# A change to a kernel

A Trainium2 kernel in raw Bass. Each change is traced through the code before it is run; then its result is given, and at the end why.

## The inputs

From the reference program:

~~~python
D_MODEL = 1024
BATCH = 1
SEQ = 512
DEPTH = 2
DEC_BATCH = 8
DEC_SEQ = 4
PAST_LEN = 2048
PAGE_SIZE = 128
N_MIXERS = 2
N_NSA = (DEPTH + 1) // 2
N_GDN = DEPTH // 2
MEM_LEN = 256
HEAD_DIM = 64
NSA_HEADS = 12
NSA_KV_HEADS = 2
NSA_GROUP = NSA_HEADS // NSA_KV_HEADS
NSA_WIDTH = NSA_HEADS * HEAD_DIM
NSA_KV_COLS = NSA_KV_HEADS * HEAD_DIM
CMP_STRIDE = 16
CMP_BLOCK = 2 * CMP_STRIDE
CMP_HIDDEN = 128
SLC_BLOCK = 64
SLC_TOPN = 16
WINDOW = 512
SLC_QBLOCK = 64
WIN_QBLOCK = 128
GDN_HEADS = 6
GDN_DK = 128
GDN_DV = 128
GDN_WIDTH = GDN_HEADS * GDN_DV
GDN_CONV = 4
GDN_CONV_CH = 2 * GDN_HEADS * GDN_DK + GDN_HEADS * GDN_DV
GDN_CHUNK = 64
XA_HEADS = 4
XA_DIM = 64
XA_WIDTH = XA_HEADS * XA_DIM
MIX_WIDTH = NSA_WIDTH + XA_WIDTH
NSA_MIX_IN = NSA_WIDTH + 6 * NSA_KV_COLS + 3 * NSA_HEADS
NSA_IN = NSA_MIX_IN + XA_WIDTH
GDN_MIX_IN = GDN_CONV_CH + GDN_WIDTH + 2 * GDN_HEADS
GDN_IN = GDN_MIX_IN + XA_WIDTH
D_FF = 4 * D_MODEL
NORM_EPS = 1e-6
L2_EPS = 1e-6
NEG_INF = -1e30
~~~

The reference program's inputs, by name, type and shape:

~~~text
x_prompt: float32 [1, 512, 1024]
x_sample: float32 [8, 4, 1024]
mem_prompt: float32 [1, 256, 1024]
cache_nsa_kv: float32 [160, 128, 1, 4, 2, 64]
cache_nsa_win: float32 [8, 1, 512, 2, 2, 64]
state_gdn_s: float32 [8, 1, 6, 128, 128]
state_gdn_conv: float32 [8, 1, 3, 2304]
cache_mem_kv: float32 [8, 2, 256, 2, 4, 64]
page_table: int32 [8, 16]
norm_mix_g: float32 [2, 1024]
norm_mem_g: float32 [2, 1024]
w_mem_kv: float32 [2, 1024, 512]
nsa_w_in: float32 [1, 1024, 1828]
cmp_pe_k: float32 [1, 32, 64]
cmp_w1_k: float32 [1, 32, 64, 128]
cmp_w2_k: float32 [1, 128, 64]
cmp_pe_v: float32 [1, 32, 64]
cmp_w1_v: float32 [1, 32, 64, 128]
cmp_w2_v: float32 [1, 128, 64]
gdn_w_in: float32 [1, 1024, 3340]
gdn_conv_w: float32 [1, 4, 2304]
gdn_a_log: float32 [1, 6]
gdn_dt_bias: float32 [1, 6]
gdn_norm_g: float32 [1, 128]
w_out: float32 [2, 1024, 1024]
norm_ffn_g: float32 [2, 1024]
w_up: float32 [2, 1024, 4096]
w_down: float32 [2, 4096, 1024]
final_norm_g: float32 [1024]
~~~

## The kernel

This version passes the check below. Parts that the changes do not touch are left out, as marked.

~~~python
from contextlib import ExitStack
import numpy as np
import concourse.bass as bass
from concourse import mybir
F32 = mybir.dt.float32
I32 = mybir.dt.int32
ALU = mybir.AluOpType
ACT = mybir.ActivationFunctionType
AX = mybir.AxisListType
P = 128
D = 1024
KT = D // P
TP, NS, DT = 512, 8, 4
TS = NS * DT
TT_ = TP + TS
HALF = TT_ // 2
MEM = 256
NKV, NG, HD = 2, 6, 64
# ... lines 19 to 22 left out
NCP = TP // 16 - 1
# ... lines 24 to 31 left out
NSA_T, GDN_T = 15, 27
ROWS = 64
Q0, CK, CV, SK, SV, WK, WV, XQ0, GT = 0, 6, 7, 8, 9, 10, 11, 12, 14
GQ, GK, GV, GZ, XQ1, BA = 0, 6, 12, 18, 24, 26
class Table:
    def __init__(self, *parts):
        self.at, self.size = {}, 0
        for name, *shape in parts:
            n = int(np.prod(shape))
            self.at[name] = (self.size, tuple(shape))
            self.size += n
COMMON = Table(("ident", P), ("ones", P), ("g_mix", 2, KT), ("g_mem", 2, KT), ("g_ffn", 2, KT), ("g_fin", KT),
               ("pe", 2, 16), ("w2", 2, HD), ("conv_w", 18, 4), ("g_o", 1), ("a_log", GH), ("dt_bias", GH),
               ("eps", 1), ("one", 1), ("onecol", 47))
PROMPT_T = Table(("dist", TP), ("cdist", 4, NCP), ("cvis", 4), ("nslope", 12))
# ... lines 47 to 50 left out
def view(ap, *shape):
    if len(shape) < 2:
        return ap
    names = "abcd"[:len(shape)]
    return ap.rearrange(f"p ({' '.join(names)}) -> p {' '.join(names)}", **dict(zip(names[1:], shape[1:])))
class Arena:
    def __init__(self, t, lo, hi):
        self.t, self.lo, self.hi = t, lo, hi
    def take(self, *shape, rows=P):
        n = int(np.prod(shape))
        assert self.lo + n <= self.hi, (self.lo, n, self.hi)
        ap = self.t[0:rows, self.lo:self.lo + n]
        self.lo += n
        return view(ap, *shape)
    def table(self, tb):
        ap = self.take(tb.size)
        return ap, {k: view(ap[:, o:o + int(np.prod(s))], *s) for k, (o, s) in tb.at.items()}
# ... lines 68 to 78 left out
def build(nc, x_in, mem_in, w_in, common_in, prompt_in, sample_in, gdn_in, pages_in, win_in, mcache_in, conv_in,
          state_in, table_in, y_out, kv_out, win_out, conv_out_p, conv_out_s, state_out_p, state_out_s, mem_out):
    with ExitStack() as ctx:
        sem = lambda name: ctx.enter_context(nc.semaphore(name))
        TOTAL = 53060
        sbuf = ctx.enter_context(nc.sbuf_tensor("sbuf", [P, TOTAL], F32))
        pages_sb = ctx.enter_context(nc.sbuf_tensor("page_table", [1, NS * NPAGE], I32))
        psum = ctx.enter_context(nc.psum_tensor("psum", [P, 8, 512], F32))
        bank = lambda b: psum[:, b, :]
        both = lambda j: psum[:, 2 * j:2 * j + 2, 0:HALF]
        halves_of = lambda ap: view(ap, 2, HALF)
        banks = lambda b, n: psum[:, b:b + n, :].rearrange("p a n -> p (a n)")
        top = Arena(sbuf, 0, TOTAL)
        _, C = top.table(COMMON)
        common_ap = sbuf[:, 0:COMMON.size]
        xT = top.take(KT, TT_)
        hT = top.take(KT, TT_)
        ring = [top.take(2048) for _ in range(4)]
# ... lines 97 to 101 left out
        big = lambda: Arena(sbuf, big0, big0 + 16384)
        pj = lambda: Arena(sbuf, pj0, pj0 + NSA_T * TT_)
        rest = lambda: Arena(sbuf, work0, TOTAL)
# ... lines 105 to 109 left out
        after_norm = lambda: Arena(sbuf, norm_end, TOTAL)
        persist = after_norm()
        gsamp = persist.take(36, rows=TS)
        pebias = persist.take(2)
        free0 = persist.lo
        free = lambda: Arena(sbuf, free0, TOTAL)
        a = free()
        mkv0 = a.take(1024)
        mkv0_end = a.lo
# ... lines 119 to 122 left out
        rstdm = a.take(MEM)
        mkv1_tmp = a.take(1024)
        proj = pj().take(NSA_T, TT_)
        page = [view(sbuf[:, big0 + 8192 * s:big0 + 8192 * (s + 1)], NPAGE, 512) for s in range(2)]
        mcache = [view(sbuf[:, big0 + 8192:big0 + 16384], NS, 1024), None]
# ... lines 128 to 134 stand in the diff
        s_sb = [a.take(4, TP) for _ in range(2)] + [None]
        qs = a.take(2, TP)
        vn = a.take(2, 4, P)
        a = free()
        s_sb[2] = a.take(4, TP)
        scp = [a.take(2, 32) for _ in range(3)]
        ptp = [a.take(4, P) for _ in range(3)]
# ... lines 142 to 150 stand in the diff
        sample_ap, ST = a.table(SAMPLE_T)
        S_NEW, S_WIN, S_WNEW, S_CMP = PAST, PAST + DT, PAST + DT + WIN, PAST + 2 * DT + WIN
        ssc = a.take(S_CMP + NCB + 1, rows=ROWS)
        pts = a.take(20, ROWS)
        ptcs = a.take(ROWS, rows=NCB)
        rank = ring[3][0:ROWS, :]
# ... lines 157 to 172 left out
        wcache = [ring[2][:, 1024 * s:1024 * (s + 1)] for s in range(2)]
        u = view(sbuf[:, pj0 + 8192 - FFT * TT_:pj0 + 8192], FFT, TT_)
# ... lines 175 to 177 left out
        mcache[1] = view(sbuf[:, pj0:pj0 + 8192], NS, 1024)
# ... lines 179 to 188 left out
        mb[1] = memory_buffers(a)
# ... lines 190 to 194 left out
        cacc = gdn_b.take(2, TP)
        rinv = rstd[:, 0:HALF]
        a = Arena(sbuf, small_end, TOTAL)
# ... lines 198 to 201 left out
        sg = [view(cacc.rearrange("p a n -> p (a n)"), NS, P), None, a.take(NS, P)]
# ... lines 203 to 211 left out
        in_panel = [sem(f"in_panel{s}") for s in range(4)]
        in_cmp = [sem(f"in_cmp{s}") for s in range(2)]
        in_pages = [sem(f"in_pages{s}") for s in range(2)]
        in_mcache, in_mkv1, in_conv = sem("in_mcache"), sem("in_mkv1"), sem("in_conv")
        in_state = [sem(f"in_state{i}") for i in range(3)]
        stored, mem_stored = sem("stored"), sem("mem_stored")
        state_stored = [sem(f"state_stored{i}") for i in range(3)]
        chain_act, chain_dve = sem("chain_act"), sem("chain_dve")
        mem_sq, mem_ss, mem_std, memn_ready, memkv_ready = map(sem, ("mem_sq", "mem_ss", "mem_std", "memn_ready",
                                                                     "memkv_ready"))
        pe_out = sem("pe_out")
        act_out = sem("act_out")
# ... lines 224 to 230 left out
        vg_done, vg_ready, w1_used, pab_ready, phid_ready, pkv_done, pkv_ready = map(
            sem, ("vg_done", "vg_ready", "w1_used", "pab_ready", "phid_ready", "pkv_done", "pkv_ready"))
        xtp_ready, psum_ready, kcp_zeroed = sem("xtp_ready"), sem("psum_ready"), sem("kcp_zeroed")
# ... lines 234 to 259 left out
        GEMMS = [("mem", 4), ("nsa_in", 8), ("w1", 2), ("window", 1), ("out0", 4), ("up0", 16), ("down0", 16),
                 ("gdn_in", 14), ("out1", 4), ("up1", 16), ("down1", 16)]
        TILES = dict(mem=4, nsa_in=NSA_T, out0=8, up0=32, down0=8, gdn_in=GDN_T, out1=8, up1=32, down1=8)
        wbase, obase, src, free_at = {}, {}, [], []
        w = o = n_src = 0
        for name, n in GEMMS:
            wbase[name], obase[name] = w, o
            for j in range(n):
                src.append(None if name == "window" else n_src)
                n_src += name != "window"
                if name in ("w1", "window"):
                    free_at.append(name)
                elif name == "mem":
                    free_at.append(o + j + 1)
                elif name.startswith("down"):
# ... lines 275 to 282 left out
        def panel_uses(slot, i):
            return i // 4 + 1 - (1 if slot == 2 and i > wbase["window"] else 0)
        ident, ones = C["ident"], C["ones"]
        block = ctx.enter_context(nc.Block())
        @block.sync
        def _(sp):
            sp.dma_start(common_ap, common_in).then_inc(in_common, 16)
            sp.dma_start(memT, mem_in).then_inc(in_mem, 16)
            def panel(i):
                slot = i % 4
                if i >= 4:
                    f = free_at[i - 4]
                    if f == "w1":
                        sp.wait_ge(w1_used, NS + 1)
                    elif f == "window":
                        sp.wait_ge(seq_done, NS)
                        for b in range(2):
                            sp.wait_ge(win_stored[b], 16 * (NS // 2))
                    else:
                        sp.wait_ge(pe_out, f)
                sp.dma_start(ring[slot], w_in[src[i]]).then_inc(in_panel[slot], 16)
            panel(0)
            sp.dma_start(xT, x_in).then_inc(in_x, 16)
# ... lines 306 to 317 stand in the diff
                    v = sp.value_load(pages_sb[0:1, s * NPAGE + p:s * NPAGE + p + 1], min_val=0, max_val=NPHYS - 1)
                    sp.dma_start(page[s % 2][:, p, cols], pages_in[bass.ds(v, 1), :, cols].rearrange("a p n -> (a p) n"))\
                        .then_inc(landed[s % 2], 16)
            def for_compression(s):
                if s >= 2:
                    sp.wait_ge(w1_used, s)
                pages(s, slice(0, 2 * P), in_cmp)
            def for_attention(s):
                if s >= 2:
                    sp.wait_ge(seq_done, s - 1)
                pages(s, slice(2 * P, 4 * P), in_pages)
                if s == 0:
                    sp.wait_ge(pe_out, 4 + NSA_T)
                if s >= 2:
                    sp.wait_ge(win_stored[s % 2], 16 * (s // 2))
                sp.dma_start(wcache[s % 2], win_in[s]).then_inc(in_pages[s % 2], 16)
            sp.wait_ge(mix_mem, 5)
            sp.dma_start(prompt_ap, prompt_in).then_inc(in_prompt_t, 16)
            for_compression(0)
            for_attention(0)
            sp.wait_ge(prompt_done, 24)
            sp.dma_start(sample_ap, sample_in).then_inc(in_sample_t, 16)
# ... lines 340 to 344 left out
            for i in range(15, wbase["gdn_in"] + 14):
                if i == 15:
                    sp.wait_ge(smax_ready, NS)
                panel(i)
                if i == wbase["gdn_in"] + 3:
                    sp.wait_ge(pe_out, obase["gdn_in"])
                    sp.wait_ge(dve_out, 16)
                    sp.dma_start(mcache[1], mcache_in[1].rearrange("s p n -> p s n")).then_inc(in_mcache, 16)
                    sp.dma_start(gdn_ap, gdn_in).then_inc(in_gdn_t, 16)
                    sp.dma_start(mkv[1], mem_out[1]).then_inc(in_mkv1, 16)
                    sp.dma_start(cbuf, conv_in).then_inc(in_conv, 16)
            for i in range(wbase["out1"], wbase["out1"] + 4):
                panel(i)
            for h in range(GH):
                if h == 0:
                    sp.wait_ge(conv_done, 19)
                    sp.wait_ge(mix_mem, 10)
                    sp.wait_ge(conv_stored, 32)
                if h >= 3:
                    sp.wait_ge(state_stored[h % 3], 16 * (h // 3))
                sp.dma_start(sg[h % 3], state_in[h]).then_inc(in_state[h % 3], 16)
            for i in range(wbase["up1"], n_panels):
                panel(i)
        @block.gpsimd
        def _(pool):
            for l in range(2):
                pool.wait_ge(memkv_ready, 2 * l + 2)
                pool.dma_start(mem_out[l], (mkv0, mkv1_tmp)[l]).then_inc(mem_stored, 16)
            pool.wait_ge(act_out, 12)
            pool.dma_start(kv_out, proj[:, CK:WV + 1, :]).then_inc(stored, 16)
# ... lines 375 to 390 left out
            pool.wait_ge(mem_stored, 32)
            pool.wait_ge(conv_stored, 32)
            for b in range(2):
                pool.wait_ge(win_stored[b], 16 * (NS // 2))
            for b in range(3):
# ... lines 396 to 404 stand in the diff
            pe.transpose(bank(0)[0:TS, 192:228], proj[0:36, GT, TP:TT_], ident[0:36, 0:36])
            for br, tile in enumerate((SV, WV)):
# ... lines 407 to 425 stand in the diff
            for kv in range(NKV):
                last = mm(bank(7)[0:NCP, 64 * kv:64 * kv + 64], phid[:, 1, kv, 0:NCP], C["w2"][:, 1, :],
                          start=True, stop=True)
            last.then_inc(pkv_done, 1)
            pe.wait_ge(pkv_ready, 1)
            pe.wait_ge(kcp_zeroed, 1)
            pe.wait_ge(vg_ready, 1)
            def scores(n):
# ... lines 434 to 438 left out
                for kv in range(NKV):
                    r = slice(64 * kv, 64 * kv + 64)
                    q = qs[r, g % 2, P * qt:P * (qt + 1)]
                    mm(bank(kv)[:, 0:nk], q, proj[r, SK, 0:nk], start=True, stop=True)
                    mm(bank(2 + kv)[:, 0:nk], q, proj[r, WK, 0:nk], start=True, stop=True)
                mm(bank(4)[:, 0:2 * NCP], qs[:, g % 2, P * qt:P * (qt + 1)], kcp, start=True, stop=True)\
                    .then_inc(ps_done, 1)
            def values(n):
                g, qt = n // 4, n % 4
                pe.wait_ge(pp_ready, n + 1)
                def turn(q):
# ... lines 450 to 455 left out
                    else:
                        for kv in range(NKV):
                            last = pe.transpose(pt[0:NCP, P * kv:P * (kv + 1)], scp[n % 3][:, kv, 0:NCP], ident)
# ... lines 459 to 462 left out
                for q in range(qt + 2):
# ... lines 464 to 466 left out
                    for kv in range(NKV):
# ... lines 468 to 481 left out
        def act_nsa_prompt(act, own):
            f = act.activation
            act.wait_ge(vg_done, 1)
            f(gnat, view(bank(0)[:, 0:192], 4, 48)[:, :, 0:36], ACT.Sigmoid)
            f(gsamp, bank(0)[0:TS, 192:228], ACT.Sigmoid)
# ... lines 487 to 497 stand in the diff
                    .then_inc(phid_ready, 1)
            act.wait_ge(pkv_done, 1)
            act.wait_ge(kcp_zeroed, 1)
            for kv in range(NKV):
                r = slice(64 * kv, 64 * kv + 64)
                f(kcp[r, kv, :], bank(6)[r, 0:NCP], ACT.Copy)
            f(vcp, bank(7)[0:NCP, 0:P], ACT.Copy).then_inc(pkv_ready, 1)
            def queries(g):
                if g >= 2:
                    act.wait_ge(ps_done, 4 * (g - 1))
                f(qs[:, g % 2, :], proj[:, Q0 + g, 0:TP], ACT.Copy, scale=HD ** -0.5).then_inc(qs_ready, 1)
            def exps(n, rows):
# ... lines 510 to 514 left out
                for kv in range(NKV if 3 in rows else 0):
                    last = f(scp[n % 3][:, kv, 0:NCP], scp[n % 3][:, kv, 0:NCP], ACT.Exp, bias=st[:, 4 + kv:5 + kv],
# ... lines 517 to 519 left out
            def turned(n, q):
                pt = bank(5 + (groups(n) + q) % 2)
                act.wait_ge(pt_done, groups(n) + q + 1)
                if q <= n % 4:
                    f(ptp[(groups(n) + q) % 3].rearrange("p r q -> p (r q)"), pt, ACT.Copy).then_inc(pt_ready, 1)
                else:
                    f(ptc.rearrange("p r q -> p (r q)"), pt[0:NCP, 0:2 * P], ACT.Copy).then_inc(pt_ready, 1)
# ... lines 527 to 529 left out
            for n in range(24):
                for q in range(n % 4 + 2):
                    turned(n, q)
                    if n < 23 and n % 4 == 0 and q == 1:
                        exps(n + 1, range(4))
                    elif n < 23 and q in (1, 2):
                        exps(n + 1, range(2 * q - 2, 2 * q))
                    if q == 1 and n % 4 == 2 and n // 4 + 2 < NG:
                        queries(n // 4 + 2)
# ... lines 539 to 555 stand in the diff
                g, qt = n // 4, n % 4
                nk, st, s, sc = P * (qt + 1), stp[:, n % 3, :], s_sb[n % 3], scp[n % 3]
                dve.wait_ge(ps_done, n + 1)
                if n >= 3:
                    dve.wait_ge(pt_done, groups(n - 2))
                slope = lambda kv: PT["nslope"][:, 6 * kv + g:6 * kv + g + 1]
                for r in range(4):
                    stt(out=s[:, r, 0:nk], in0=PT["dist"][:, TP - nk:TP], scalar=slope(r % 2), in1=bank(r)[:, 0:nk],
                        op0=ALU.mult, op1=ALU.add)
                for kv in range(NKV):
                    last = stt(out=sc[:, kv, 0:NCP], in0=PT["cdist"][:, qt, :], scalar=slope(kv),
                               in1=bank(4)[:, NCP * kv:NCP * (kv + 1)], op0=ALU.mult, op1=ALU.add)
# ... lines 568 to 570 left out
                dve.tensor_reduce(st[:, 4:6], sc[:, :, 0:NCP], AX.X, ALU.max, negate=True)\
                    .then_inc(pmax_ready, 1)
            def scaled(n):
# ... lines 574 to 580 left out
                tt(sc[:, :, 0:NCP], sc[:, :, 0:NCP], bcast(st[:, 20:22], P, 2, NCP), ALU.mult)\
# ... lines 582 to 594 left out
        def pe_nsa_sample(pe):
            mm = pe.matmul
            w1 = [view(ring[kind], 16, P) for kind in range(2)]
            def compress(s, quarters):
# ... lines 599 to 605 left out
                for quarter in quarters:
                    kind, half = quarter // 2, quarter % 2
                    for lp in range(8):
                        last = mm(bank(6 + kind)[:, 2 * P * half:2 * P * (half + 1)], w1[kind][:, 8 * half + lp, :],
                                  page[s % 2][:, :, P * kind + 16 * lp:P * kind + 16 * lp + 16],
                                  start=lp == 0, stop=lp == 7)
                if 3 in quarters:
                    last.then_inc(w1_used, 1)
            def compressed(s):
                pe.wait_ge(hid_ready, s + 1)
                for kv in range(NKV):
                    mm(bank(6)[64 * kv:64 * kv + 64, 0:NCB], C["w2"][:, 0, :], chid[:, 0, kv, 0:NCB],
                       start=True, stop=True)
                for kv in range(NKV):
                    last = mm(bank(6)[0:NCB, P + 64 * kv:P + 64 * kv + 64], chid[:, 1, kv, 0:NCB], C["w2"][:, 1, :],
# ... lines 621 to 629 left out
            def scores(s):
# ... lines 631 to 634 left out
                pg, kn = page[s % 2], slice(TP + DT * s, TP + DT * (s + 1))
# ... lines 636 to 638 left out
                mm(bank(5)[0:ROWS, 0:DT], qb, proj[:, SK, kn], start=True, stop=True)
                mm(bank(5)[0:ROWS, DT:2 * DT], qb, proj[:, WK, kn], start=True, stop=True)
# ... lines 641 to 645 left out
            def turn(s, to, at, n):
                for j in range(n):
                    last = pe.transpose(to[:, ROWS * j:ROWS * (j + 1)], ssc[:, at + P * j:at + P * (j + 1)],
# ... lines 649 to 696 left out
        def act_nsa_sample(act, own):
            f = act.activation
            def halves(s):
                act.wait_ge(w1_used, s + 2)
# ... lines 701 to 708 left out
            def hidden(s):
                if s:
                    act.wait_ge(kvc_done, s)
                for kind in range(2):
                    act.wait_ge(hsum_ready, 2 * s + kind + 1)
# ... lines 714 to 719 left out
                f(vc[:, s % 2, :], bank(6)[0:NCB, P:2 * P], ACT.Copy).then_inc(kvc_ready, 1)
            halves(0)
            hidden(0)
            for s in range(NS):
# ... lines 724 to 727 left out
                f(grt, bank(7)[0:ROWS, 256:292], ACT.Copy).then_inc(vnew_ready, 1)
# ... lines 729 to 736 left out
                f(ptn[:, 1, :], bank(3)[0:DT, 4 * ROWS:5 * ROWS], ACT.Copy).then_inc(spt_ready, 1)
# ... lines 738 to 748 left out
                f(ptn[:, 0, :], bank(4)[0:DT, 64:128], ACT.Copy).then_inc(spt_ready, 1)
                if s < NS - 1:
                    hidden(s + 1)
        def dve_nsa_sample(dve, own):
# ... lines 753 to 756 left out
            def queries(s):
# ... lines 758 to 765 left out
                dve.tensor_copy(vst[:, 1, :], proj[:, WV, kn]).then_inc(qb_ready, 1)
            def half_sum(s):
                dve.wait_ge(cab_ready, s + 1)
                for kind in range(2):
                    h = [cab[:, kind, i, :].rearrange("p (k c) -> p k c", k=2) for i in range(2)]
                    tt(h[0][:, :, 0:NCB], h[0][:, :, 0:NCB], h[1][:, :, 1:NCB + 1], ALU.add).then_inc(hsum_ready, 1)
            queries(0)
            half_sum(0)
            for s in range(NS):
# ... lines 775 to 793 left out
                tt(ssc[:, 0:PAST], banks(0, 4)[0:ROWS, :], ST["b_slc"][0:ROWS, :], ALU.add).then_inc(slc_biased, 1)
# ... lines 795 to 828 left out
        HALVES = ((0, 3), (3, 6))
# ... lines 830 to 853 left out
        def pe_gdn(pe):
# ... lines 855 to 859 left out
            pe.transpose(bank(6)[0:TS, 64:76], gproj[0:12, BA, TP:TT_], ident[0:12, 0:12]).then_inc(ba_done, 1)
# ... lines 861 to 996 left out
        def column_squares(act, first, tiles, src_):
            for c in range(tiles):
                if c >= 2:
                    act.wait_ge(cn_ss, first + c - 1)
                act.activation(sq[:, c % 2, :], src_(c), ACT.Square).then_inc(cn_sq, 1)
        def row_roots(act, first, tiles, scale):
            act.wait_ge(cn_ss, first + tiles)
            act.activation(rinv[0:2 * tiles, :], bank(7)[0:2 * tiles, 0:HALF], ACT.Sqrt,
                           bias=C["eps"][0:2 * tiles, :], scale=scale).then_inc(cn_std, 1)
        def act_gdn(act, own):
# ... lines 1007 to 1012 left out
            f(spl, spl, ACT.Ln, bias=C["one"]).then_inc(gat_ready, 1)
            for ci, (R, cols, squares, merges) in enumerate(CHUNKS):
# ... lines 1015 to 1061 left out
                for h in range(GH):
                    act.wait_ge(vns_done, h + 1)
                    f(vnw[0:R, h, :], bank(3 + h % 2)[0:R, 0:P], ACT.Copy).then_inc(vns_ready, 1)
                act.wait_ge(qs_done, GH)
                f(mixT[:, 0:GH, cols], view(bank(5)[:, 0:GH * TS], GH, TS), ACT.Copy).then_inc(qs_read, 1)
# ... lines 1067 to 1069 left out
        def dve_convolution(dve, own):
# ... lines 1071 to 1073 left out
            for c in range(18):
                x, acc = gproj[:, c, 0:TP], cacc[:, c % 2, :]
                dve.wait_ge(act_out, done + c + 1)
# ... lines 1077 to 1101 left out
        def dve_gdn(dve, own):
# ... lines 1103 to 1113 left out
            dve.tensor_copy(sst1, C["one"]).then_inc(ban_ready, 1)
# ... lines 1115 to 1128 left out
            for ci, (R, cols, squares, merges) in enumerate(CHUNKS):
# ... lines 1130 to 1133 left out
                half = lambda t, x: t[0:R, HALVES[x][0]:HALVES[x][1], 0:R]
# ... lines 1135 to 1162 left out
                for x in range(2):
# ... lines 1164 to 1167 left out
                    tt(half(tt_, x), half(pwt, x), heads(ident, 3), ALU.add).then_inc(inv_dve[x], 1)
                    n[x].dve += 1
                def add(t, pair, x):
                    return tt(half(t, x), half(t, x), from_bank(pair, x), ALU.add)
                for k in range(squares):
# ... lines 1173 to 1177 left out
                    for x in range(2):
# ... lines 1179 to 1183 left out
                        add(tt_, BC, x).then_inc(inv_dve[x], 1)
                        n[x].dve += 1
                for k in range(merges):
                    for x in range(2):
# ... lines 1188 to 1192 left out
                        add(tt_, BC, x).then_inc(inv_dve[x], 1)
                        n[x].dve += 1
                        if k < merges - 1:
                            add(tn, BB, x).then_inc(inv_dve[x], 1)
# ... lines 1197 to 1208 left out
                for h in range(GH):
# ... lines 1210 to 1215 left out
                    tt(sg[h % 3], sg[h % 3], view(banks(6, 2), NS, P), ALU.add).then_inc(snew_ready, 1)
# ... lines 1217 to 1228 left out
        def _(pe):
            mm = pe.matmul
            def square_sums(n, k, at=None):
                at = k if at is None else at
                pe.wait_ge(sq_ready, at + n * KT + 1)
                for half in range(2):
                    last = mm(both(3)[:, half, :], ones, halves_of(sq[:, k % 2, :])[:, half, :],
                              start=k == 0, stop=k == KT - 1)
                last.then_inc(sq_used, 1)
            def gemm(name, ktiles, rhs, inputs=None, norm=None):
                wb, tiles, eb = wbase[name], TILES[name], evac_base[name]
                evac = act_out if name in ("nsa_in", "up0", "gdn_in", "up1") else dve_out
                per = 8 if ktiles == KT else 2
                def tile(i, j, t):
                    if not isinstance(t, int) or t >= 2:
                        pe.wait_ge(evac, eb + t - 1)
                    elif name[:4] == "down":
                        pe.wait_ge(act_out, evac_base[f"up{name[4]}"] + 31 + t)
                    for k in range(ktiles):
                        hp = j // 2 if ktiles == KT else 2 * j + k // 16
                        slot = (wb + hp) % 4
                        if (ktiles == KT and j % 2 == 0 and k == 0) or (ktiles != KT and k % 16 == 0):
                            pe.wait_ge(in_panel[slot], 16 * (panel_uses(slot, wb + hp) + i))
                        if ktiles == KT:
                            lhs = view(ring[slot], KT, 256)[:, k, P * (j % 2):P * (j % 2 + 1)]
                        else:
                            lhs = view(ring[slot], 16, P)[:, k % 16, :]
                        if inputs and j == 0:
                            pe.wait_ge(inputs[0], inputs[1] + k + 1)
                        for half in range(2):
                            last = mm(both(j % 2)[:, half, :], lhs, halves_of(rhs[:, k, :])[:, half, :],
                                      start=k == 0, stop=k == ktiles - 1)
                    last.then_inc(pe_out, 1)
# ... lines 1262 to 1285 left out
            def memory_kv():
                for l in range(2):
                    pe.wait_ge(memn_ready, KT * (l + 1))
                    pe.wait_ge(in_panel[2 * l], 16)
                    wk, wv = view(ring[2 * l], KT, MEM), view(ring[2 * l + 1], KT, MEM)
# ... lines 1291 to 1294 left out
                    last.then_inc(pe_out, 1)
                    pe.wait_ge(in_panel[2 * l + 1], 16)
# ... lines 1297 to 1300 left out
                    last.then_inc(pe_out, 1)
            def memory_attention(l):
                pr = (proj, gproj)[l]
                xq = (XQ0, XQ1)[l]
                kmem, vmem = view(mkv[l][:, 0:512], 2, MEM), view(mkv[l][:, 512:1024], 2, MEM)
                b = mb[l]
                pe.wait_ge(act_out, (NSA_T, NSA_T + 32 + GDN_T)[l])
                if l:
                    pe.wait_ge(in_mkv1, 16)
                else:
                    pe.wait_ge(memkv_ready, 2)
# ... lines 1312 to 1320 left out
                def sample_scores():
                    pe.wait_ge(in_mcache, 16 * (l + 1))
                    pe.wait_ge(qm_ready, l + 1)
                    pe.wait_ge(xs_ready, 5 * l + 3)
                    for s in range(NS):
                        for hp in range(2):
                            last = mm(bank(0)[:, 0:MEM], b["qm"][:, MEM * s + P * hp:MEM * s + P * (hp + 1)],
                                      mcache[l][:, s, MEM * hp:MEM * (hp + 1)],
                                      start=s == hp == 0, stop=s == NS - 1 and hp == 1)
                    last.then_inc(xm_ready, 1)
                def values(n):
# ... lines 1332 to 1350 left out
                    else:
                        for s in range(NS):
                            for hp in range(2):
                                for m in range(2):
                                    last = mm(bank(6)[:, 64 * hp + 8 * s:64 * hp + 8 * s + 8],
                                              mcache[l][:, s, 512 + MEM * m + P * hp:512 + MEM * m + P * (hp + 1)],
                                              pt[:, m, 0, 16 * s + 8 * hp:16 * s + 8 * hp + 8],
                                              start=m == 0, stop=m == 1)
                    last.then_inc(xo_done, 1)
                scores(0)
# ... lines 1361 to 1366 stand in the diff
                    elif n == 2:
                        sample_scores()
                    values(n)
            memory_sums()
# ... lines 1371 to 1376 stand in the diff
            pe_nsa_sample(pe)
            pe.wait_ge(seq_done, NS)
            gemm("out0", KT, mixT, norm=1)
            gemm("up0", KT, hT, inputs=(h_ready, KT))
            gemm("down0", FFT, u, inputs=(u_ready, 0), norm=2)
# ... lines 1382 to 1388 left out
        def _(act):
            own = Chain(act, chain_act)
            f = act.activation
            def norm(n):
# ... lines 1393 to 1403 left out
                f(halves_of(rstd), both(3), ACT.Sqrt, bias=C["eps"], scale=1.0 / D).then_inc(std_ready, 1)
            def convolved(t):
                if 2 <= t < 20:
                    act.wait_ge(conv_acc, t - 1)
                    f(gproj[:, t - 2, 0:TP], cacc[:, t % 2, :], ACT.Silu).then_inc(conv_done, 1)
                if t == 22:
                    act.wait_ge(conv_acc, 19)
                    f(gproj[:, 0:18, TP:TT_], sacc.rearrange("p c s t -> p c (s t)"), ACT.Silu).then_inc(conv_done, 1)
                if t == GZ + GH:
                    act.wait_ge(act_out, evac_base["gdn_in"] + GZ + GH)
# ... lines 1414 to 1416 left out
            def copy_out(name, dst, after=lambda t: None):
                for t in range(TILES[name]):
                    act.wait_ge(pe_out, obase[name] + t + 1)
                    f(halves_of(dst[:, t, :]), both(t % 2), ACT.Copy).then_inc(act_out, 1)
                    after(t)
            def up_out(l):
                with act.Fori(0, 16) as i:
                    for j in range(2):
                        dst = u[:, bass.ds(2 * i + j, 1), :].rearrange("p a n -> p (a n)")
                        act.wait_ge(pe_out, obase[f"up{l}"] + 1 + j + 2 * i)
                        act.nop(nofuse=True)
                        f(halves_of(dst), both(j), ACT.Relu).then_inc(act_out, 1)
                        act.wait_ge(act_out, evac_base[f"up{l}"] + 1 + j + 2 * i)
                        act.nop(nofuse=True)
                        f(dst, dst, ACT.Square).then_inc(u_ready, 1)
            def memory_norm():
# ... lines 1433 to 1436 left out
                f(rstdm, bank(0)[:, 0:MEM], ACT.Sqrt, bias=C["eps"], scale=1.0 / D).then_inc(mem_std, 1)
            def memory_kv():
                for l in range(2):
                    for half in range(2):
                        act.wait_ge(pe_out, 2 * l + half + 1)
                        f((mkv0, mkv1_tmp)[l][:, 512 * half:512 * (half + 1)], bank(1 + 2 * l + half), ACT.Copy)\
                            .then_inc(memkv_ready, 1)
            def memory_attention(l):
                b = mb[l]
# ... lines 1446 to 1450 left out
                    for r in range(heads):
                        last = f(b["sm"][n % 2][:, r, :], bank(2 * (n % 2) + r // 2)[:, MEM * (r % 2):MEM * (r % 2 + 1)]
                                 if n < 4 else bank(0)[:, 0:MEM], ACT.Exp, scale=HD ** -0.5,
                                 bias=b["stat"][:, n % 2, r:r + 1], accum_out=b["stat"][:, n % 2, 4 + r:5 + r])
                    last.then_inc(xs_ready, 1)
# ... lines 1456 to 1461 stand in the diff
                        act.wait_ge(xo_done, 5 * l + n - 1)
                    for m in range(2):
                        last = f(b["pt"][n % 2][:, m, 0:heads, :].rearrange("p r q -> p (r q)"),
                                 bank(4 + m)[:, 0:P * heads], ACT.Copy)
                    last.then_inc(xpt_ready, 1)
# ... lines 1467 to 1474 left out
            copy_out("nsa_in", proj)
# ... lines 1476 to 1492 left out
        def _(dve):
# ... lines 1494 to 1501 left out
            def residual(name):
                for t in range(8):
                    dve.wait_ge(pe_out, obase[name] + t + 1)
                    x = halves_of(xT[:, t, :])
                    tt(x, x, both(t % 2), ALU.add).then_inc(dve_out, 1)
            def memory_kv():
                dve.wait_ge(mem_std, 1)
                own(dve.reciprocal(rstdm, rstdm))
                for l in range(2):
                    for k in range(KT):
                        stt(out=memn[:, l, k, :], in0=memT[:, k, :], scalar=C["g_mem"][:, l, k:k + 1], in1=rstdm,
                            op0=ALU.mult, op1=ALU.mult).then_inc(memn_ready, 1)
            def memory_attention(l):
                b = mb[l]
                pr, xq = (proj, gproj)[l], (XQ0, XQ1)[l]
                own(dve.memset(b["qm"], 0.0))
                dve.wait_ge(act_out, (NSA_T, NSA_T + 32 + GDN_T)[l])
                for hp in range(2):
                    for hh in range(2):
                        r = slice(64 * hh, 64 * hh + 64)
                        dst = b["qm"][r, :].rearrange("p (s c) -> p s c", s=NS)
                        at = P * hp + 8 * hp + 4 * hh
                        last = dve.tensor_copy(dst[:, :, at:at + DT],
                                               pr[r, xq + hp, TP:TT_].rearrange("p (s t) -> p s t", s=NS))
# ... lines 1526 to 1539 left out
                def output(n):
                    dve.wait_ge(xo_done, 5 * l + n + 1)
                    if n < 4:
                        dve.tensor_copy(mixT[:, 6:8, P * n:P * (n + 1)], view(bank(6)[:, 0:2 * P], 2, P))\
                           .then_inc(mix_mem, 1)
                    else:
                        for hh in range(2):
                            r = slice(64 * hh, 64 * hh + 64)
                            o = bank(6)[r, 0:P].rearrange("p (h s c) -> p h s c", h=2, s=NS)
                            last = dve.tensor_copy(
                                mixT[r, 6:8, TP:TT_].rearrange("p h (s t) -> p h s t", s=NS),
                                o[:, :, :, 4 * hh:4 * hh + DT])
                        last.then_inc(mix_mem, 1)
                maxima(0)
                maxima(1)
                for n in range(5):
# ... lines 1556 to 1561 stand in the diff
                        output(n - 1)
# ... lines 1563 to 1568 stand in the diff
            residual("out0")
            norm(1, C["g_ffn"][:, 0, :])
            residual("down0")
            norm(2, C["g_mix"][:, 1, :])
            dve_convolution(dve, own)
# ... lines 1574 to 1576 left out
            norm(3, C["g_ffn"][:, 1, :])
            residual("down1")
            norm(4, C["g_fin"])
def constants():
# ... lines 1581 to 1588 left out
    d = ar(P)[:, None] + TP - P - ar(TP)[None]
    c["dist"] = np.where(d >= 0, d, -NEG).astype(f)
    pos = ar(P)[:, None, None] + P * ar(4)[None, :, None]
    d = pos - (16 * ar(NCP) + 31)[None, None]
# ... lines 1593 to 1596 left out
    kv, g, t = row // 32, row % 32 // 4, row % 4
# ... lines 1598 to 1626 left out
def pack(tb, parts):
    out = [np.ascontiguousarray(np.asarray(parts[k], np.float32).reshape(P, -1)) for k in tb.at]
    assert [a.shape[1] for a in out] == [int(np.prod(s)) for _, s in tb.at.values()], [a.shape for a in out]
    return np.concatenate(out, 1)
def kernel(**inputs):
# ... lines 1632 to 1653 left out
    heads = lambda x: x.reshape(-1, NKV, NG, HD).transpose(0, 2, 1, 3).reshape(x.shape[0], -1)
    gates = w[:, 1536:1572].reshape(D, NKV, NG, 3)[..., [1, 2, 0]].transpose(0, 2, 3, 1).reshape(D, 36)
# ... lines 1656 to 1660 left out
    w1 = np.stack([lpair(a[k][0]).reshape(P, 2048) for k in ("cmp_w1_k", "cmp_w1_v")])
    panels = np.concatenate([wide(a["w_mem_kv"][0]), wide(a["w_mem_kv"][1]), wide(nsa_in), w1, wide(out0),
                             wide(a["w_up"][0]), tall(a["w_down"][0]), wide(gdn_w), wide(wo[1]),
                             wide(a["w_up"][1]), tall(a["w_down"][1])])
    kv = a["cache_nsa_kv"][:, :, 0]
    ck = kv[:, :, 0:2].reshape(NPHYS, 8, 8, 2, 2, NKV, HD).transpose(0, 3, 6, 4, 2, 5, 1).reshape(NPHYS, P, 256)
# ... lines 1667 to 1673 left out
    arrays = dict(
        x=np.concatenate([cols(a["x_prompt"][0]), cols(a["x_sample"].reshape(TS, D))], 2),
        mem=cols(a["mem_prompt"][0]), w=panels, common=pack(COMMON, c), prompt=pack(PROMPT_T, c),
        sample=pack(SAMPLE_T, c), gdn=pack(GDN_TB, c), pages=pages, win=win, mcache=np.concatenate([mk, mv], 3),
# ... lines 1678 to 1683 left out
    for name, v in arrays.items():
        v = np.ascontiguousarray(v)
        ins[f"in_{name}"] = v
        args.append(nc.dram_tensor(f"in_{name}", v.shape, mybir.dt.from_np(v.dtype), kind="ExternalInput").ap())
    for name, shape in outs.items():
        args.append(nc.dram_tensor(f"out_{name}", shape, F32, kind="ExternalOutput").ap())
# ... lines 1690 to 1708 left out
~~~

## The check

Each version is built for the chip and then run in the instruction-level simulator with its race detector on. The run must end, and the outputs must be finite and agree with the reference within bounds. A version can fail by a data race, a semaphore race, a deadlock, NaN or inf, wrong values, a read of memory that it has not written, or a refusal by the build. The simulator fills memory that was never written with NaN and refuses most reads of bytes that still belong to an earlier tile.

## Change 1, to the kernel above

~~~diff
--- before.py
+++ after.py
@@ -128,7 +128,12 @@
         def memory_buffers(a):
             return dict(sm=[a.take(4, MEM) for _ in range(2)], pt=[a.take(2, 4, P) for _ in range(2)],
                         stat=a.take(2, 16), qm=a.take(NS * (2 * P + 16)))
-        mb = [memory_buffers(Arena(sbuf, mkv0_end, TOTAL)), None]
+        a = Arena(sbuf, mkv0_end, TOTAL)
+        mb = [memory_buffers(a), None]
+        CX = NKV * TP // 16 + 2
+        xtp = a.take(2, 8, CX)
+        pab = a.take(2, 2, CX)
+        phid = a.take(2, 2, 32)
         mkv = [mkv0, None]
         a = Arena(sbuf, big0 + 8192, big0 + 16384)
         prompt_ap, PT = a.table(PROMPT_T)
@@ -142,9 +147,6 @@
         ptc = a.take(2, P, rows=NCP)
         stp = a.take(3, 24)
         gnat = a.take(4, 36)
-        xtp = a.take(2, 8, 2, 32)
-        pab = a.take(2, 2, 64)
-        phid = a.take(2, 2, 32)
         kcp = a.take(2, NCP)
         vcp = a.take(P, rows=NCP)
         a = free()
@@ -306,12 +308,12 @@
             for i in range(1, 4):
                 panel(i)
             sp.dma_start(pages_sb[:, :], table_in).then_inc(in_table, 16)
-            sp.wait_ge(memn_ready, 2 * KT)
-            sp.wait_ge(pe_out, 4)
-            sp.wait_ge(mem_stored, 32)
-            sp.dma_start(mcache[0], mcache_in[0].rearrange("s p n -> p s n")).then_inc(in_mcache, 16)
             for i in range(4, 14):
                 panel(i)
+                if i == 8:
+                    sp.wait_ge(memn_ready, 2 * KT)
+                    sp.wait_ge(mem_stored, 32)
+                    sp.dma_start(mcache[0], mcache_in[0].rearrange("s p n -> p s n")).then_inc(in_mcache, 16)
             sp.wait_ge(in_table, 16)
             def pages(s, cols, landed):
                 for p in range(NPAGE):
@@ -396,9 +398,37 @@
                 pool.wait_ge(state_stored[b], 16 * (GH // 3))
         ident, ones = C["ident"], C["ones"]
         groups = lambda n: sum(m % 4 + 2 for m in range(n))
+        def compress_prompt(pe):
+            w1 = [view(ring[kind], 16, P) for kind in range(2)]
+            pe.wait_ge(in_panel[0], 16 * panel_uses(0, wbase["w1"]))
+            pe.wait_ge(in_panel[1], 16 * panel_uses(1, wbase["w1"] + 1))
+            pe.wait_ge(xtp_ready, 1)
+            for kind in range(2):
+                for half in range(2):
+                    at = CX * (2 * kind + half)
+                    for lp in range(8):
+                        last = pe.matmul(bank(7)[:, at:at + CX], w1[kind][:, 8 * half + lp, :], xtp[:, kind, lp, :],
+                                         start=lp == 0, stop=lp == 7)
+            last.then_inc(w1_used, 1)
+        def chunks_of_prompt(dve):
+            dve.wait_ge(act_out, CV + 1)
+            for kind in range(2):
+                for kv in range(NKV):
+                    src_ = proj[64 * kv:64 * kv + 64, CK + kind, 0:TP].rearrange("p (c l two) -> p two l c", two=2, l=8)
+                    for two in range(2):
+                        dve.tensor_copy(xtp[64 * two:64 * two + 64, kind, :, 32 * kv:32 * kv + 32], src_[:, two, :, :])
+                last = dve.tensor_copy(xtp[:, kind, :, 64:66],
+                                       C["pe"][:, kind, :].rearrange("p (half l) -> p l half", half=2))
+            last.then_inc(xtp_ready, 1)
+        def block_sums_of_prompt(dve, own):
+            dve.wait_ge(pab_ready, 1)
+            own(dve.tensor_tensor(pebias, pab[:, :, 0, 64], pab[:, :, 1, 65], ALU.add))
+            for kind in range(2):
+                part = pab[:, kind, :, 0:64].rearrange("p h (k c) -> p h k c", k=2)
+                dve.tensor_tensor(phid[:, kind, :, 0:NCP], part[:, 0, :, 0:NCP], part[:, 1, :, 1:NCP + 1], ALU.add)\
+                    .then_inc(psum_ready, 1)
         def pe_nsa_prompt(pe):
             mm = pe.matmul
-            w1 = [view(ring[kind], 16, P) for kind in range(2)]
             pe.wait_ge(mix_mem, 5)
             for j in range(4):
                 pe.transpose(bank(0)[:, 48 * j:48 * j + 36], proj[0:36, GT, P * j:P * (j + 1)], ident[0:36, 0:36])
@@ -407,19 +437,6 @@
                 for j in range(4):
                     last = pe.transpose(bank(1 + br)[:, P * j:P * (j + 1)], proj[:, tile, P * j:P * (j + 1)], ident)
             last.then_inc(vg_done, 1)
-            pe.wait_ge(in_panel[0], 16 * panel_uses(0, wbase["w1"]))
-            pe.wait_ge(in_panel[1], 16 * panel_uses(1, wbase["w1"] + 1))
-            for kind in range(2):
-                for lp in range(16):
-                    mm(bank(3)[:, kind:kind + 1], w1[kind][:, lp, :], C["pe"][:, kind, lp:lp + 1],
-                       start=lp == 0, stop=lp == 15)
-            pe.wait_ge(xtp_ready, 1)
-            for kind in range(2):
-                for half in range(2):
-                    for lp in range(8):
-                        last = mm(bank(4 + kind)[:, 64 * half:64 * half + 64], w1[kind][:, 8 * half + lp, :],
-                                  xtp[:, kind, lp, :, :].rearrange("p k c -> p (k c)"), start=lp == 0, stop=lp == 7)
-            last.then_inc(w1_used, 1)
             pe.wait_ge(phid_ready, 2)
             for kv in range(NKV):
                 mm(bank(6)[64 * kv:64 * kv + 64, 0:NCP], C["w2"][:, 0, :], phid[:, 0, kv, 0:NCP], start=True, stop=True)
@@ -487,11 +504,6 @@
             for br in range(2):
                 last = f(vn[:, br, :, :].rearrange("p j c -> p (j c)"), bank(1 + br), ACT.Copy)
             last.then_inc(vg_ready, 1)
-            act.wait_ge(w1_used, 1)
-            own(f(pebias, bank(3)[:, 0:2], ACT.Copy))
-            for kind in range(2):
-                last = f(pab[:, kind, :, :].rearrange("p h c -> p (h c)"), bank(4 + kind)[:, 0:P], ACT.Copy)
-            last.then_inc(pab_ready, 1)
             for kind in range(2):
                 act.wait_ge(psum_ready, kind + 1)
                 f(phid[:, kind, :, 0:NCP], phid[:, kind, :, 0:NCP], ACT.Silu, bias=pebias[:, kind:kind + 1])\
@@ -539,17 +551,6 @@
         def dve_nsa_prompt(dve, own):
             tt, ts, stt = dve.tensor_tensor, dve.tensor_scalar, dve.scalar_tensor_tensor
             dve.memset(kcp, 0.0).then_inc(kcp_zeroed, 1)
-            for kind in range(2):
-                for kv in range(NKV):
-                    src_ = proj[64 * kv:64 * kv + 64, CK + kind, 0:TP].rearrange("p (c l two) -> p two l c", two=2, l=8)
-                    for two in range(2):
-                        last = dve.tensor_copy(xtp[64 * two:64 * two + 64, kind, :, kv, :], src_[:, two, :, :])
-            last.then_inc(xtp_ready, 1)
-            dve.wait_ge(pab_ready, 1)
-            for kind in range(2):
-                part = pab[:, kind, :, :].rearrange("p h (k c) -> p h k c", k=2)
-                tt(phid[:, kind, :, 0:NCP], part[:, 0, :, 0:NCP], part[:, 1, :, 1:NCP + 1], ALU.add)\
-                    .then_inc(psum_ready, 1)
             dve.wait_ge(in_prompt_t, 16)
             dve.wait_ge(vg_ready, 1)
             def biased(n):
@@ -1361,6 +1362,8 @@
                 scores(1)
                 if l:
                     row_sums(pe, 0, 12)
+                else:
+                    compress_prompt(pe)
                 for n in range(5):
                     if n < 2:
                         scores(n + 2)
@@ -1371,6 +1374,7 @@
             for k in range(KT):
                 square_sums(0, k)
             memory_kv()
+            pe.wait_ge(memkv_ready, 3)
             gemm("nsa_in", KT, hT, inputs=(h_ready, 0))
             memory_attention(0)
             pe_nsa_prompt(pe)
@@ -1456,6 +1460,9 @@
                 def turned(n):
                     if l and n == 0:
                         row_roots(act, 0, 12, 1.0)
+                    elif n == 0:
+                        act.wait_ge(w1_used, 1)
+                        f(pab.rearrange("p k h c -> p (k h c)"), bank(7)[:, 0:4 * CX], ACT.Copy).then_inc(pab_ready, 1)
                     heads = 4 if n < 4 else 1
                     act.wait_ge(xt_done, 5 * l + n + 1)
                     if n >= 2:
@@ -1556,6 +1563,8 @@
                     scaled(n)
                     if l and n == 0:
                         row_reciprocals(dve, 24, 1)
+                    elif n == 0:
+                        block_sums_of_prompt(dve, own)
                     if n < 3:
                         maxima(n + 2)
                     if n:
@@ -1563,6 +1572,7 @@
                 output(4)
             memory_kv()
             norm(0, C["g_mix"][:, 0, :])
+            chunks_of_prompt(dve)
             memory_attention(0)
             dve_nsa_prompt(dve, own)
             dve_nsa_sample(dve, own)
~~~

### Trace

1. The diff, in order.
 - Buffers: `xtp` [2,8,66], `pab` [2,2,66] and `phid` [2,2,32] now follow `mb[0]` in its arena. `kcp` and `vcp` slide down 1408 words.
 - Sync: the `mcache[0]` load moves behind `panel(8)`, and its `pe_out` wait is dropped.
 - New helpers: `compress_prompt` (PE, bank 7), `chunks_of_prompt` and `block_sums_of_prompt` (DVE).
 - Old blocks go from `pe_nsa_prompt` (banks 3, 4, 5), from its ACT part and from its DVE part.
 - PE: calls `compress_prompt` after `scores(1)` for l=0, and gains `pe.wait_ge(memkv_ready, 3)`.
 - ACT: copies bank 7 to `pab` in `turned(0)`. DVE: runs the block sums at n=0, and the chunks after `norm(0)`.

2. Addresses relative to `free0`. `mkv0` is 0..1024. In `mb[0]`, `sm` is 1024..3072, `pt` 3072..5120, `stat` to 5152, `qm` to 7328. Then `xtp` is 7328..8384, `pab` to 8648, `phid` to 8776. The prompt set is `s_sb[2]` 0..2048, `scp` to 2240, `ptp` to 3776, `ptc` to 4032, `stp` to 4104, `gnat` to 4248, `kcp` to 4310, `vcp` to 4438. `phid`, live into the prompt phase, lies above all of these.

3. Does it fit in 53060 words? COMMON is 606, `xT` and `hT` 8704, the ring 8192: 17502. With 16384 for big and 8192 at `pj0`, 42078. If the norm buffers are 2x544 + 544 = 1632 and `mixT` has no space of its own, `free0` is 43710 + 38 = 43748, and `phid` ends at 52524 words, 210096 of 212240 bytes. The layout lines at 97 to 109 are left out, so this total is an estimate. It fits on those assumptions and cannot be closed.

4. Does `xtp` lie over the memory-norm buffers? If `memT` and `memn` followed `mkv0_end`, `mkv1_tmp` could reach into `xtp`, and DVE waits only `act_out >= 8`. Tile 7 needs panel 7, issued before the `mem_stored` wait. So the place of `mkv1_tmp` matters, and lines 119 to 122 are left out. The printed waits point elsewhere: `mcache[0]`, at `big0 + 8192`, waits on `memn_ready` and `mem_stored`, and in the old version on `pe_out` 4. Those are the last uses of `memT`, `mkv1_tmp` and `memn`. Also, DVE clears `qm` before its `act_out` wait, which would meet PE reads of `memn` in the old code if `memn` lay after `mkv0_end`. The evidence favours the big area, disjoint from `xtp`.

5. Is the dropped `pe_out` 4 needed for `mcache[0]`? `mem_stored` 32 needs both stores, and the second waits `memkv_ready` 4. ACT gives that only after `act.wait_ge(pe_out, 2 * l + half + 1)` with value 4. Closed without the left-out `free_at` lines.

6. Panels 4 to 8 now start before `mem_stored`. Panel 4 waits `pe_out` 1, after the last read of `ring[0]` by `wk`. Panels 5, 6 and 7 wait 2, 3 and 4. The first gemm tiles use `both(0)` and `both(1)`, banks 0 to 3, while memory K/V sit in banks 1 to 4. The new wait `memkv_ready >= 3` covers ACT's reads of banks 1, 2 and 3, and ACT's earlier read of bank 0. Bank 4 is next written in memory attention, after `act_out` 15, which ACT reaches after its fourth copy. No PSUM conflict.

7. Is `mkv0` stored before `s_sb[2]` overwrites it? Panel 9 is issued after the `mem_stored` wait, and tiles 10 and 11 need it. `act_out` 15, awaited by DVE in memory attention, follows. Closed.

8. `chunks_of_prompt`: `CX` = 2*512//16 + 2 = 66. CK and CV are tiles 6 and 7, so `act_out >= 8` covers both. Each source is [64,8,32], into columns 32*kv. Columns 64 and 65 take `pe` as [P,8,2]. Together all 66 columns of each (kind, l) are written in both partition halves. `xtp_ready` sits on the last copy, and the Trainium skill's VectorE page has a DVE op not start until the pipe empties.

9. `compress_prompt`: panels 12 and 13 are slots 0 and 1. Offsets are 0, 66, 132 and 198, ending at 264, inside the 512 of bank 7. The four groups run one after another. By the Trainium skill's PSUM page a later `first_mm` clears bits but not data, so finished groups stand. Norm 0's ACT read of `both(3)` precedes `h_ready`; the visible memory attention uses banks 0 to 6. The row sums in bank 7 belong to l=1.

10. The bias: column 64 of half 0 is w1 taps 0..7 with `pe` 0..7, and column 65 of half 1 is taps 8..15 with `pe` 8..15. `pab[:, :, 0, 64] + pab[:, :, 1, 65]` is the old 16-tap sum. Both operands are [P,2] in SBUF at partition 0. Part [h,k,c] with c 0..30 plus 1..31 matches the old sums. The flat ACT copy of 264 columns has the order (kind, half, c) of `at`. Values agree.

11. A cycle? DVE runs the chunks before memory attention, so PE gets `xtp_ready`. PE runs `scores(0)` and `scores(1)`, then compresses; ACT's `turned(0)` takes `w1_used` 1 before `xt_done`; DVE, after `scaled(0)`, takes `pab_ready` before `maxima(2)`. ACT must reach `turned(0)` without `maxima(2)`. ACT's loop is left out, but l=1 places `row_roots` and `row_reciprocals` at these two points with the same dependence of DVE on ACT, so that order is live. SP's wait on `mem_stored` depends only on pool and ACT work of the memory phase.

12. Reads of `pebias` and `phid`: DVE writes `pebias` under `own`, then increments `psum_ready` twice. ACT waits `kind + 1` before Silu, and PE waits `phid_ready` 2. PE's next write to bank 7 follows, after ACT's read. `w1_used` still gets one prompt increment, so the counts `s + 2` and `NS + 1` stand.

13. The moved `kcp` and `vcp`, 4248..4438, now lie in `pt[1]` (4096..5120). `dve.memset(kcp, 0.0)` comes after `output(4)`, which waits `xo_done` 5. PE read `pt[1]` in `values(3)`, before that increment, and ACT's writes came earlier. ACT writes `vcp` after `pkv_done`. Closed.

14. Removed waits in the prompt phase: banks 3, 4 and 5 no longer hold compression results. PE begins with `mix_mem` 5, which follows all memory-attention reads of banks 0 to 6. `scores` then waits for nothing that was removed.

15. Weighing: no fault follows from the printed lines. The riskiest new access is DVE's early write of `xtp`, closed for its input by `dve.wait_ge(act_out, CV + 1)`. Remaining doubts are the left-out layout (a race over `mkv1_tmp`, or the space). The forecast is that the version passes.

Verdict before the run: it passes the check (chance of passing: 84 in 100).

### Result

The version passed the check.

## Why change 1 passed

A near version failed with a data race:

~~~text
PsumBankConflict: PSUM bank conflict (core 0): PE WRITE(psum) and the earlier Activation READ(psum) both use PSUM bank 1, partitions 0-31, and nothing orders them: the earlier instruction is Activation instruction #19 and engine PE is only synchronized with Activation instructions through #18.
Prior Instruction I-9722 : ACT Activation wait:S[pe_out]>=1 out=[dt.float32@sbuf_set+43748:[[53060, 128], [1, 512]]] in=[dt.float32@psum_set+512:[[4096, 128], [1, 512]], 0, 1, 0] func=ActivationFunctionType.Copy  update:S[memkv_ready]++1
[cut]
~~~

From that version to this one:

~~~diff
--- before.py
+++ after.py
@@ -1375,4 +1375,5 @@
                 square_sums(0, k)
             memory_kv()
+            pe.wait_ge(memkv_ready, 3)
             gemm("nsa_in", KT, hT, inputs=(h_ready, 0))
             memory_attention(0)
~~~

The easiest place to break was PSUM bank reuse. The change issues panels 4 to 8 before the `mem_stored` wait that used to precede panel 4. Through panel 4, that wait had also ordered the first `nsa_in` matmuls after ACT's copies of the memory K/V. Panel 4 now waits only for `pe_out` 1, which shows that PE finished writing bank 1, not that ACT has read it. The gemm alternates `both(0)` and `both(1)`, banks 0 to 3, while ACT's copies read banks 1 to 4.

`pe.wait_ge(memkv_ready, 3)` covers the copies of banks 1, 2 and 3. It cannot deadlock: the copies wait for `pe_out`, and PE has already issued the `memory_kv` matmuls that raise it. Bank 4 is outside the gemm; its later use follows `act_out` 15.

The near version lacks only this line. Its message names an ACT Copy waiting `pe_out` 1, reading bank 1, writing at 43748 and incrementing `memkv_ready`: the first K copy into `mkv0`. The PE write is cut; likely it is the first gemm tile in `both(0)`. PE was ordered only through ACT #18, and the copy is #19.

The deciding rule, from the message and the PSUM page, is that two engines on one bank and quadrant must be ordered. A pass in the simulator settles nothing about the chip.

The trace in hindsight. Step 6 decided it: the new wait covers ACT's reads of banks 1, 2 and 3. Step 15 ranked the `xtp` write as riskier, though the near run broke at the bank.

Step 8 is false in "has a DVE op not start until the pipe empties": the VectorE page adds that "A next op that is not held starts earlier". Its conclusion survives by that page's model: the last copy's output starts in quadrant 0 after one starting in quadrant 2, so it is held.

The message's 43748 matches step 3's estimate of `free0`. Step 11 is too narrow in "depends only on pool and ACT work": ACT's copies wait for `pe_out` from PE's `memory_kv`, which waits for DVE's `memn_ready`. Its conclusion survives, since PE issues `memory_kv` before the gemm.

Steps 3, 4, 6 and 11 lean on left-out layout or ACT order. The pass settles space, the doubt over `mkv1_tmp` and the ACT loop order for the simulator.

To carry over. When a load is moved ahead of a wait, list the PSUM banks that the load's consumers write, and check that each earlier reader of those banks is still awaited: a matmul's own completion count does not show that its result was read.
